# A change to a kernel

A Trainium2 kernel in Tile. Each change is traced through the code before it is run; then its result is given, and at the end why.

## The inputs

From the reference program:

~~~python
D_MODEL = 1024
BATCH = 1
SEQ = 2048
DEPTH = 1
DEC_BATCH = 8
DEC_SEQ = 1
PAST_LEN = 4096
PAGE_SIZE = 128
HEAD_DIM = 64
A_W = D_MODEL // 4
B_W = D_MODEL // 4
C_W = D_MODEL // 2
H_A = A_W // HEAD_DIM
H_C = C_W // HEAD_DIM
IN_W = 2 * A_W + 2 * B_W + 3 * C_W + H_C
CHUNK = 128
CONV_W = 31
FFN_CONV_W = 3
D_FF = ((8 * D_MODEL // 3 + 127) // 128) * 128
Q_BLOCK = 128
SCALE = HEAD_DIM ** -0.5
EPS = 1e-6
FORGET_BIAS = 4.0
kernel_name = 'hybrid_gmlp_conformer_fox_decoder_step'
~~~

The reference program's inputs, by name, type and shape:

~~~text
x_prompt: float32 [1, 2048, 1024]
x_sample: float32 [8, 1, 1024]
cache_k: float32 [1, 320, 128, 8, 64]
cache_v: float32 [1, 320, 128, 8, 64]
cache_logf: float32 [1, 320, 128, 8]
state_conv: float32 [1, 8, 30, 256]
state_ffn_conv: float32 [1, 8, 2, 5632]
page_table: int32 [8, 32]
c_prompt: float32 [1, 1024]
c_sample: float32 [8, 1024]
norm1_g: float32 [1, 1024]
norm2_g: float32 [1, 1024]
w_ada: float32 [1, 1024, 6144]
b_ada: float32 [1, 6144]
w_in: float32 [1, 1024, 2568]
b_forget: float32 [1, 8]
a_ln_g: float32 [1, 256]
a_ln_b: float32 [1, 256]
w_s: float32 [1, 4, 128, 128]
b_s: float32 [1, 4, 128]
conv_w: float32 [1, 31, 256]
conv_b: float32 [1, 256]
conv_ln_g: float32 [1, 256]
conv_ln_b: float32 [1, 256]
mix_g: float32 [1, 1024]
w_out: float32 [1, 1024, 1024]
w_up: float32 [1, 1024, 5632]
ffn_conv_w: float32 [1, 3, 5632]
ffn_conv_b: float32 [1, 5632]
w_down: float32 [1, 2816, 1024]
final_g: float32 [1024]
~~~

## The kernel

This version passes the check below. Parts that the changes do not touch are left out, as marked.

~~~python
from contextlib import ExitStack
import concourse.bass as bass
from concourse import mybir
from concourse.masks import make_identity
F32 = mybir.dt.float32
F32R = mybir.dt.float32r
BF16 = mybir.dt.bfloat16
I32 = mybir.dt.int32
AF = mybir.ActivationFunctionType
ALU = mybir.AluOpType
AX = mybir.AxisListType
PSUM = bass.MemoryType.PSUM
P = 128
D = 1024
KT = D // P
SEQ = 2048
T = 512
NCH = SEQ // T
NB = T // P
NS = 8
IN_W = 2568
OA, OB, OQ, OK, OV = 0, 512, 1024, 1536, 2048
DFF = 2816
NFF = DFF // P
CW = 31
EPS = 1e-6
NEG = -1.0e30
def r(ap):
    return ap.bitcast(F32R)
def f(ap):
    return ap.bitcast(F32)
class Kernel:
    def __init__(self, tc, I, O, stop=None, dbg=None):
        self.tc, self.nc, self.I, self.O = tc, tc.nc, I, O
        self.dbg = dbg or {}
        with ExitStack() as ctx:
            self.const = ctx.enter_context(tc.tile_pool(name="const", bufs=1))
            self.small = ctx.enter_context(tc.tile_pool(name="small", bufs=3))
            self.ps = ctx.enter_context(tc.tile_pool(name="ps", bufs=1, space=PSUM))
            self.scratch()
            with ExitStack() as c1:
                self.local = c1.enter_context(tc.tile_pool(name="local", bufs=1))
# ... lines 43 to 56 left out
    def acc(self):
        return self.ps.tile([P, 2, 512], F32, name="acc", bufs=3)
    def misc(self):
        return self.ps.tile([P, 512], F32, name="misc", bufs=2)
    def rstd(self, out, ssq, n):
        nc = self.nc
        nc.vector.tensor_scalar(out=out, in0=ssq, scalar1=1.0 / n, scalar2=EPS, op0=ALU.mult, op1=ALU.add)
        rows, cols = out.shape
        nc.gpsimd.tensor_tensor(out=out, in0=out, in1=self.mhalf[:rows, :].broadcast_to([rows, cols]), op=ALU.pow)
    def mm3(self, out, lh, ll, rh, rl, start, stop):
        nc = self.nc
        nc.tensor.matmul(out, lhsT=lh, rhs=rh, start=start, stop=False)
        nc.tensor.matmul(out, lhsT=lh, rhs=rl, start=False, stop=False)
        nc.tensor.matmul(out, lhsT=ll, rhs=rh, start=False, stop=stop)
# ... lines 71 to 88 left out
        self.zs_d = d([NS, IN_W], F32, name="zs_d")
    def constants(self):
        nc, I, const = self.nc, self.I, self.const
        self.ident = const.tile([P, P], F32, name="ident")
        make_identity(nc, self.ident)
        self.mhalf = const.tile([P, 1], F32, name="mhalf")
        nc.vector.memset(self.mhalf, -0.5)
        self.ones = const.tile([P, P], F32, name="ones")
        nc.vector.memset(self.ones, 1.0)
        self.tri = self.local.tile([P, P], F32, name="tri")
        nc.gpsimd.affine_select(out=self.tri, in_=self.ones, pattern=[[1, P]], compare_op=ALU.is_ge, fill=0.0,
                                base=0, channel_multiplier=-1)
        self.sel = const.tile([P, NS], F32, name="sel")
# ... lines 102 to 104 left out
        self.pv = const.tile([P, 32], F32, name="pv")
        self.convw = self.local.tile([P, 2, CW], F32, name="convw")
        self.wsT = self.local.tile([P, 4, P], F32, name="wsT")
        with self.tc.tile_pool(name="ld", bufs=1) as ld:
            rows = ld.tile([32, P], F32, name="rows")
# ... lines 110 to 118 left out
            cw = ld.tile([CW, 256], F32, name="cw")
# ... lines 120 to 124 left out
            ws = ld.tile([P, 4, P], F32, name="ws")
# ... lines 126 to 129 left out
            wst = ld.tile([P, 4, P], F32, name="wst")
# ... lines 131 to 133 left out
        self.bc = self.local.tile([P, 4, 256], F32, name="bc")
        for i, n in enumerate(("a_ln_g", "a_ln_b", "conv_ln_g", "conv_ln_b")):
            nc.sync.dma_start(out=self.bc[:, i, :], in_=I[n].partition_broadcast(P))
        self.bf = const.tile([P, 8], F32, name="bf")
        nc.sync.dma_start(out=self.bf, in_=I["b_forget"].partition_broadcast(P))
    def phase0(self, ctx):
        nc, I, tc, const = self.nc, self.I, self.tc, self.const
        self.modT = const.tile([P, 48, 9], F32, name="modT")
        self.csT = self.local.tile([P, KT, 32], F32, name="csT")
        pool = ctx.enter_context(tc.tile_pool(name="p0", bufs=1))
        c = pool.tile([9, D], F32, name="c")
        nc.sync.dma_start(out=c[0:8, :], in_=I["c_sample"])
        nc.sync.dma_start(out=c[8:9, :], in_=I["c_prompt"])
        cs = pool.tile([9, D], F32, name="cs")
        nc.scalar.activation(out=cs, in_=c, func=AF.Silu)
        nc.vector.memset(self.csT, 0.0)
        ps = self.misc()
# ... lines 151 to 153 left out
        wp = ctx.enter_context(tc.tile_pool(name="wada", bufs=4))
        def piece(k):
            w = wp.tile([P, 4, 512], F32, name="wada")
            nc.sync.dma_start(out=w, in_=I["w_ada"][k * P:(k + 1) * P, 0:2048].rearrange("p (j n) -> p j n", j=4))
            return [w[:, j, :] for j in range(4)]
        for _ in self.ada(0, pool, piece):
            pass
        self.s1 = const.tile([P, KT, 9], F32, name="s1")
        nc.vector.scalar_tensor_tensor(out=self.s1, in0=self.modT[:, 8:16, :], scalar=1.0,
                                       in1=self.pv[:, 0:8].unsqueeze(2).broadcast_to([P, KT, 9]), op0=ALU.add, op1=ALU.mult)
    def ada(self, g, pool, piece):
        nc, I = self.nc, self.I
        bias = pool.tile([P, 512], F32, name="ada_b")
        nc.gpsimd.memset(bias, 0.0)
        for j in range(4):
            nc.sync.dma_start(out=bias[32 * j:32 * j + 9, :],
                              in_=I["b_ada"][:, 2048 * g + 512 * j:2048 * g + 512 * (j + 1)].partition_broadcast(9))
        ps = self.misc()
        for k in range(KT):
            ws = piece(k)
            for j in range(4):
                nc.tensor.matmul(ps[32 * j:32 * (j + 1), :], lhsT=self.csT[:, k, :], rhs=ws[j], start=k == 0, stop=k == KT - 1)
            yield
        mod = pool.tile([P, 512], F32, name="ada_m")
        nc.vector.tensor_tensor(out=mod, in0=ps, in1=bias, op=ALU.add)
        for j in range(4):
            nc.sync.dma_start(out=self.mod_d[:, 2048 * g + 512 * j:2048 * g + 512 * (j + 1)], in_=mod[32 * j:32 * j + 9, :])
        pt = self.misc()
        for t in range(4):
            nc.tensor.transpose(pt[:, t * P:(t + 1) * P], mod[:, t * P:(t + 1) * P], self.ident)
        for j in range(4):
            nc.vector.tensor_copy(out=self.modT[:, 16 * g + 4 * j:16 * g + 4 * (j + 1), :],
                                  in_=pt.rearrange("p (t c) -> p t c", t=4)[:, :, 32 * j:32 * j + 9])
        yield
    def phase1(self, ctx):
        nc, I, tc, const = self.nc, self.I, self.tc, self.const
        self.p1 = ctx.enter_context(tc.tile_pool(name="p1", bufs=2))
        self.wp = ctx.enter_context(tc.tile_pool(name="w1", bufs=8))
        self.carry = self.local.tile([P, 8], F32, name="carry")
        nc.vector.memset(self.carry, 0.0)
        self.halo = self.local.tile([P, 2, CW - 1], F32, name="halo")
        nc.vector.memset(self.halo, 0.0)
        self.hsT = None
        h = self.norm1(0)
        for _ in h:
            pass
        self.norm_sample()
        ada = self.ada_rest()
        self.tasks = []
        for c in range(NCH):
            hh, hl = self.hT
            nxt = self.norm1(c + 1) if c + 1 < NCH else iter(())
            steps = [("gate", 0), ("a", 0), ("A", 0), ("A", 1), ("k", 0), ("q", 0), ("k", 1), ("q", 1), ("v", 0), ("v", 1)]
            for n, (kind, i) in enumerate(steps):
                self.group(c, kind, i, hh, hl)
                self.advance()
                if n >= 2:
                    next(nxt, None)
                if c in (1, 2):
                    next(ada, None)
            for _ in nxt:
                pass
        while self.tasks:
            self.advance()
        for _ in ada:
            pass
    def later(self, gen, delay=0):
        self.tasks.append([gen, delay])
    def advance(self):
        for t in list(self.tasks):
            if t[1] > 0:
                t[1] -= 1
                continue
            try:
                t[1] = next(t[0]) or 0
            except StopIteration:
                self.tasks.remove(t)
    def ada_rest(self):
        for g in (1, 2):
            def piece(k):
                ws = []
                for j in range(4):
                    w = self.wp.tile([P, 2, 260], F32, name="raw", bufs=4)
                    w = w.rearrange("p a b -> p (a b)")[:, 0:512]
                    c0 = 2048 * g + 512 * j
                    self.nc.sync.dma_start(out=w, in_=self.I["w_ada"][k * P:(k + 1) * P, c0:c0 + 512])
                    ws.append(w)
                return ws
            yield from self.ada(g, self.p1, piece)
    def norm1(self, c):
        nc, I = self.nc, self.I
        p1 = self.p1
        ssq = self.small.tile([P, NB], F32, name="ssq")
        xs = []
        for b in range(NB):
            x = p1.tile([P, D], F32, name="x", bufs=4)
            t0 = c * T + b * P
            nc.sync.dma_start(out=x, in_=I["x_prompt"][t0:t0 + P, :])
            junk = p1.tile([P, D], BF16, name="junk", bufs=1)
            nc.scalar.activation(out=junk, in_=x, func=AF.Square, accum_out=ssq[:, b:b + 1])
            xs.append(x)
        rs = self.small.tile([P, NB], F32, name="rs")
        self.rstd(rs, ssq, D)
        yield
        for b in range(NB):
            nc.vector.tensor_scalar(out=xs[b], in0=xs[b], scalar1=rs[:, b:b + 1], scalar2=None, op0=ALU.mult)
        hh = p1.tile([P, KT, T], F32R, name="hh")
        hl = p1.tile([P, KT, T], F32R, name="hl")
        for k2 in range(KT // 2):
            ps = self.acc()
            for k in range(2):
                for b in range(NB):
                    kk = 2 * k2 + k
                    nc.tensor.transpose(ps[:, k, b * P:(b + 1) * P], xs[b][:, kk * P:(kk + 1) * P], self.ident)
            for k in range(2):
                self.modulate(ps[:, k, :], hh[:, 2 * k2 + k, :], hl[:, 2 * k2 + k, :],
                              self.s1[:, 2 * k2 + k, 8:9], self.modT[:, 2 * k2 + k, 8:9], p1)
            yield
        self.hT = hh, hl
    def modulate(self, ps, hi, lo, scale, shift, pool):
        nc = self.nc
        h = pool.tile([P, T], F32, name="hmod", bufs=2)
        nc.scalar.activation(out=h, in_=ps, func=AF.Identity, bias=shift, scale=scale)
        nc.scalar.copy(out=hi, in_=h)
        nc.vector.tensor_tensor(out=lo, in0=h, in1=f(hi), op=ALU.subtract)
    def norm_sample(self):
        nc, I = self.nc, self.I
        xs = self.p1.tile([NS, D], F32, name="xs", tag="t4", bufs=6)
        nc.sync.dma_start(out=xs, in_=I["x_sample"])
        self.hsT = self.const.tile([P, KT, 32], F32, name="hsT")
        self.sample_h(xs, self.s1, self.modT[:, 0:8, :], self.p1)
    def sample_h(self, x, s, shift, pool):
        nc = self.nc
        junk = pool.tile([P, D], BF16, name="junk", bufs=1)[0:NS, :]
        ssq = self.small.tile([NS, 1], F32, name="ssq_s")
        nc.scalar.activation(out=junk, in_=x, func=AF.Square, accum_out=ssq)
        rs = self.small.tile([NS, 1], F32, name="rs_s")
        self.rstd(rs, ssq, D)
        xn = pool.tile([NS, D], F32, name="xn_s", tag="t4", bufs=6 if pool is self.p1 else 1)
        nc.vector.tensor_scalar(out=xn, in0=x, scalar1=rs, scalar2=None, op0=ALU.mult)
        ps = self.misc()
        for k in range(KT):
            nc.tensor.transpose(ps[:, NS * k:NS * (k + 1)], xn[:, k * P:(k + 1) * P], self.ident[:NS, :NS])
        nc.vector.memset(self.hsT, 0.0)
        v = self.hsT[:, :, 0:NS]
        nc.vector.tensor_tensor(out=v, in0=ps[:, 0:KT * NS].rearrange("p (k s) -> p k s", s=NS), in1=s[:, :, 0:NS], op=ALU.mult)
        nc.vector.tensor_tensor(out=v, in0=v, in1=shift[:, :, 0:NS], op=ALU.add)
    def weights(self, w, c0, n, sample=None):
        nc = self.nc
        hi, lo = [], []
        for k2 in range(KT // 2):
            raw = self.wp.tile([P, 2, 260], F32, name="raw", bufs=4)
            nc.sync.dma_start(out=raw[:, :, 0:n], in_=w[2 * k2 * P:2 * (k2 + 1) * P, c0:c0 + n].rearrange("(k p) n -> p k n", p=P))
            wh = self.wp.tile([P, 2, 260], F32R, name="wh")
            wl = self.wp.tile([P, 2, 260], F32R, name="wl")
            nc.scalar.copy(out=wh[:, :, 0:n], in_=raw[:, :, 0:n])
            nc.gpsimd.tensor_tensor(out=wl[:, :, 0:n], in0=raw[:, :, 0:n], in1=f(wh[:, :, 0:n]), op=ALU.subtract)
            for k in range(2):
                hi.append(wh[:, k, 0:n])
                lo.append(wl[:, k, 0:n])
                if sample is not None:
                    kk = 2 * k2 + k
                    j = kk % 4
                    nc.tensor.matmul(sample[32 * j:32 * (j + 1), 0:n], lhsT=self.hsT[:, kk, :], rhs=raw[:, k, 0:n],
                                     start=kk < 4, stop=kk >= 4)
        return hi, lo
    def group(self, c, kind, i, hh, hl):
        nc = self.nc
        n = 260 if kind == "v" else 256
        c0 = {"k": OK, "q": OQ, "v": OV, "gate": OB + 256, "a": OB, "A": OA}[kind] + i * n
        smp = self.misc() if c == 0 else None
        wh, wl = self.weights(self.I["w_in"], c0, n, smp)
        if c == 0:
            part = self.p1.tile([P, 260], F32, name="part", bufs=1)
            nc.scalar.copy(out=part[:, 0:n], in_=smp[:, 0:n])
            ps = self.misc()
            nc.tensor.matmul(ps[0:NS, 0:n], lhsT=self.sel, rhs=part[:, 0:n], start=True, stop=True)
            zs = self.p1.tile([NS, 260], F32, name="zs", bufs=1)
            nc.scalar.copy(out=zs[:, 0:n], in_=ps[0:NS, 0:n])
            nc.sync.dma_start(out=self.zs_d[:, c0:c0 + n], in_=zs[:, 0:n])
        if kind in ("k", "q", "gate", "a"):
            ps = self.acc()
            for m in range(2):
                for k in range(KT):
                    self.mm3(ps[:, m, :], wh[k][:, m * P:(m + 1) * P], wl[k][:, m * P:(m + 1) * P], hh[:, k, :], hl[:, k, :],
                             k == 0, k == KT - 1)
            getattr(self, "end_" + kind)(c, i, ps)
        elif kind == "A":
            ps = self.acc()
            v = ps.rearrange("p a (b n) -> p (a b) n", n=256)
            for b in range(NB):
                for k in range(KT):
                    bs = slice(b * P, (b + 1) * P)
                    self.mm3(v[:, b, :], hh[:, k, bs], hl[:, k, bs], wh[k], wl[k], k == 0, k == KT - 1)
            self.end_A(c, i, v)
        else:
            for b2 in range(NB // 2):
                ps = self.acc()
                for b in range(2):
                    bs = slice((2 * b2 + b) * P, (2 * b2 + b + 1) * P)
                    for k in range(KT):
                        self.mm3(ps[:, b, 0:n], hh[:, k, bs], hl[:, k, bs], wh[k], wl[k], k == 0, k == KT - 1)
                self.end_v(c, i, b2, ps)
    def split_out(self, ps, scale, dh, dl, rows, cols):
        nc = self.nc
        hi = self.p1.tile([P, 2, T], F32R, name="sp_h", tag="sp", bufs=3)
        lo = self.p1.tile([P, 2, T], F32R, name="sp_l", tag="sp", bufs=3)
        nc.scalar.activation(out=hi, in_=ps, func=AF.Copy, scale=scale)
        nc.vector.scalar_tensor_tensor(out=lo, in0=ps, scalar=scale, in1=f(hi), op0=ALU.mult, op1=ALU.subtract)
        for src, dst in ((hi, dh), (lo, dl)):
            nc.sync.dma_start(out=dst[rows, cols].rearrange("(m p) t -> p m t", p=P), in_=f(src))
    def end_q(self, c, i, ps):
        self.split_out(ps, 0.125, self.qh_d, self.ql_d, slice(256 * i, 256 * (i + 1)), slice(c * T, (c + 1) * T))
    def end_k(self, c, i, ps):
        nc = self.nc
        kf = self.p1.tile([P, 2, T], F32, name="sig", tag="t4", bufs=6)
        nc.scalar.copy(out=kf, in_=ps)
        self.split_out(ps, 1.0, self.kh_d, self.kl_d, slice(256 * i, 256 * (i + 1)), slice(c * T, (c + 1) * T))
        pt = self.acc().rearrange("p a (b n) -> p (a b) n", n=256)
        for b in range(NB):
            for m in range(2):
                nc.tensor.transpose(pt[:, b, m * P:(m + 1) * P], kf[:, m, b * P:(b + 1) * P], self.ident)
        kt = self.p1.tile([P, NB, 256], F32, name="kt", tag="t4", bufs=6)
        nc.vector.tensor_copy(out=kt, in_=pt)
        nc.sync.dma_start(out=self.O[2][c * T:(c + 1) * T, 256 * i:256 * (i + 1)].rearrange("(b p) n -> p b n", p=P), in_=kt)
    def end_v(self, c, i, b2, ps):
        nc = self.nc
        if b2 == 0 and i == 0:
            self.lf_raw = self.p1.tile([P, NB, 8], F32, name="lf_raw")
        n = 260 if i == 0 else 252
        vt = self.p1.tile([P, 2, 260], F32, name="vt")
        nc.vector.tensor_copy(out=vt[:, :, 0:n], in_=ps[:, :, 0:n])
# ... lines 386 to 388 left out
        if i == 1:
            nc.vector.tensor_tensor(out=self.lf_raw[:, 2 * b2:2 * b2 + 2, :], in0=ps[:, :, 252:260],
                                    in1=self.bf.unsqueeze(1).broadcast_to([P, 2, 8]), op=ALU.add)
            if b2 == 1:
                self.end_logf(c)
    def log_sigmoid(self, out, x, pool):
        nc = self.nc
        sh = list(x.shape)
        w = [pool.tile([P] + sh[1:], F32, name=f"ls{i}", bufs=1)[:sh[0]] for i in range(4)]
        u, s, s2, a = w
        nc.vector.tensor_scalar(out=a, in0=x, scalar1=-1.0, scalar2=None, op0=ALU.mult)
        nc.vector.tensor_tensor(out=a, in0=a, in1=x, op=ALU.min)
        nc.scalar.activation(out=u, in_=a, func=AF.Exp)
        nc.vector.tensor_scalar(out=s2, in0=u, scalar1=2.0, scalar2=None, op0=ALU.add)
        nc.vector.reciprocal(out=s, in_=s2)
        nc.vector.tensor_tensor(out=s, in0=s, in1=u, op=ALU.mult)
        nc.vector.tensor_tensor(out=s2, in0=s, in1=s, op=ALU.mult)
        n = 9
        nc.vector.memset(a, 1.0 / (2 * n + 1))
        for i in range(n - 1, -1, -1):
            nc.vector.tensor_tensor(out=a, in0=a, in1=s2, op=ALU.mult)
            nc.vector.tensor_scalar(out=a, in0=a, scalar1=1.0 / (2 * i + 1), scalar2=None, op0=ALU.add)
        nc.vector.tensor_tensor(out=a, in0=a, in1=s, op=ALU.mult)
        nc.vector.tensor_scalar(out=u, in0=x, scalar1=0.0, scalar2=None, op0=ALU.min)
        nc.vector.scalar_tensor_tensor(out=out, in0=a, scalar=-2.0, in1=u, op0=ALU.mult, op1=ALU.add)
    def end_logf(self, c):
        nc = self.nc
        lf = self.p1.tile([P, NB, 8], F32, name="lf")
        self.log_sigmoid(lf, self.lf_raw, self.p1)
        nc.sync.dma_start(out=self.O[4][c * T:(c + 1) * T, :].rearrange("(b p) h -> p b h", p=P), in_=lf)
        lf2 = lf.rearrange("p b h -> p (b h)")
        ps = self.misc()
        nc.tensor.matmul(ps[:, 0:32], lhsT=self.tri, rhs=lf2, start=True, stop=True)
        nc.tensor.matmul(ps[:, 32:64], lhsT=self.ones, rhs=lf2, start=True, stop=True)
        cum = self.p1.tile([P, NB, 8], F32, name="cum")
        for b in range(NB):
            nc.vector.tensor_tensor(out=cum[:, b, :], in0=ps[:, 8 * b:8 * b + 8], in1=self.carry, op=ALU.add)
            nc.vector.tensor_tensor(out=self.carry, in0=ps[:, 32 + 8 * b:40 + 8 * b], in1=self.carry, op=ALU.add)
        pt = self.misc()
        nc.tensor.transpose(pt[0:32, 0:P], cum.rearrange("p b h -> p (b h)"), self.ident)
        hi = self.p1.tile([32, P], F32R, name="cumh")
        lo = self.p1.tile([32, P], F32R, name="cuml")
        nc.scalar.activation(out=hi, in_=pt[0:32, 0:P], func=AF.Copy, scale=-1.0)
        nc.vector.scalar_tensor_tensor(out=lo, in0=pt[0:32, 0:P], scalar=-1.0, in1=f(hi), op0=ALU.mult, op1=ALU.subtract)
        for src, dst in ((hi, self.ch_d), (lo, self.cl_d)):
            for b in range(NB):
                nc.sync.dma_start(out=dst[:, c * T + b * P:c * T + (b + 1) * P], in_=f(src[8 * b:8 * b + 8, :]))
    def end_gate(self, c, i, ps):
        self.sig = self.p1.tile([P, 2, T], F32, name="sig", tag="t4", bufs=6)
        self.nc.scalar.activation(out=self.sig, in_=ps, func=AF.Sigmoid)
    def end_a(self, c, i, ps):
        nc, p1 = self.nc, self.p1
        glu = p1.tile([P, 2, T + CW - 1], F32, name="glu", bufs=1)
        nc.vector.tensor_copy(out=glu[:, :, 0:CW - 1], in_=self.halo)
        nc.vector.tensor_tensor(out=glu[:, :, CW - 1:], in0=ps, in1=self.sig, op=ALU.mult)
        nc.vector.tensor_copy(out=self.halo, in_=glu[:, :, T:])
        self.later(self.conv(c, glu), 1)
    def conv(self, c, glu):
        nc, p1 = self.nc, self.p1
        y = p1.tile([P, 2, T], F32, name="cv", bufs=1)
# ... lines 449 to 460 left out
        if c == NCH - 1:
# ... lines 462 to 464 left out
            cp = p1.tile([CW - 1, 256], F32, name="cp", bufs=1)
# ... lines 466 to 468 left out
        ps = self.acc().rearrange("p a (b n) -> p (a b) n", n=256)
# ... lines 470 to 472 left out
        t = p1.tile([P, NB, 256], F32, name="yb", tag="t4", bufs=6)
# ... lines 474 to 478 left out
    def layer_norm(self, out, x, nb, g, b):
        nc = self.nc
        rows = out.shape[0]
        mv = self.small.tile([P, nb, 2], F32, name=f"mv{nb}")[:rows]
        for i in range(nb):
            st = self.small.tile([P, 6], F32, name="bn")[:rows]
            nc.vector.bn_stats(out=st, in_=x[:, i, :])
            nc.vector.bn_aggr(out=mv[:, i, :], in_=st)
        rs = self.small.tile([P, nb], F32, name=f"lrs{nb}")[:rows]
# ... lines 488 to 494 left out
    def rms_scale(self, y):
        nc, p1 = self.nc, self.p1
        ssq = self.small.tile([P, NB], F32, name="ssq")
        for b in range(NB):
            junk = p1.tile([P, D], BF16, name="junk", bufs=1)
            nc.scalar.activation(out=junk[:, 0:256], in_=y[:, b, :], func=AF.Square, accum_out=ssq[:, b:b + 1])
        rs = self.small.tile([P, NB], F32, name="rs")
        self.rstd(rs, ssq, 256)
        for b in range(NB):
            nc.vector.tensor_scalar(out=y[:, b, :], in0=y[:, b, :], scalar1=rs[:, b:b + 1], scalar2=None, op0=ALU.mult)
    def rms_split(self, c, y, k0):
        nc, p1 = self.nc, self.p1
        ps = self.acc()
# ... lines 508 to 510 left out
        hi = p1.tile([P, 2, T], F32R, name="sp_h", tag="sp", bufs=3)
        lo = p1.tile([P, 2, T], F32R, name="sp_l", tag="sp", bufs=3)
# ... lines 513 to 518 left out
    def end_A(self, c, i, ps):
        nc, p1 = self.nc, self.p1
        za = p1.tile([P, NB, 256], F32, name="za", tag="t4", bufs=6)
        nc.scalar.activation(out=za, in_=ps, func=AF.Gelu)
        if i == 0:
            self.u = za
            return
        vl = p1.tile([P, NB, 256], F32, name="vl", tag="t4", bufs=6)
        self.layer_norm(vl, za, NB, self.bc[:, 0, :], self.bc[:, 1, :])
        self.later(self.gating(c, self.u, vl), 1)
    def gating(self, c, u, vl):
        nc = self.nc
        pg = self.acc().rearrange("p a (b n) -> p (a b) n", n=256)
        ya = self.p1.tile([P, NB, 256], F32, name="ya", tag="t4", bufs=6)
        for h in range(4):
            nc.tensor.matmul(pg[:, h, :], lhsT=self.wsT[:, h, :], rhs=vl[:, :, 64 * h:64 * (h + 1)], start=True, stop=True)
            nc.vector.scalar_tensor_tensor(out=ya[:, :, 64 * h:64 * (h + 1)], in0=pg[:, h, :].rearrange("p (b d) -> p b d", d=64),
                                           scalar=self.pv[:, 26 + h:27 + h], in1=u[:, :, 64 * h:64 * (h + 1)],
                                           op0=ALU.add, op1=ALU.mult)
        self.rms_scale(ya)
        yield 1
        self.rms_split(c, ya, 0)
    def phase2(self, ctx):
        nc, tc = self.nc, self.tc
        self.p2 = ctx.enter_context(tc.tile_pool(name="p2", bufs=2))
        kq = ctx.enter_context(tc.tile_pool(name="kq", bufs=1))
        self.identb = kq.tile([P, P], BF16, name="identb")
        nc.vector.tensor_copy(out=self.identb, in_=self.ident)
        self.mask = kq.tile([P, 2, P], BF16, name="mask")
# ... lines 548 to 553 left out
        for s in range(4):
            t = [kq.tile([P, SEQ], F32, name=f"{n}_{s}") for n in ("k1", "q1", "k2", "q2")]
# ... lines 556 to 570 left out
        k1, q1, k2, q2 = self.kq[h % 4]
# ... lines 572 to 581 left out
    def rows_pair(self, p):
        for h in (2 * p, 2 * p + 1):
            self.load_head(h)
        for h in (2 * p, 2 * p + 1):
            yield from self.rows(h)
    def rows(self, h):
        nc = self.nc
        k1, q1, k2, q2 = self.kq[h % 4]
        nm = self.p2.tile([P, 16, 2], F32, name="nm")
        l = self.p2.tile([P, 16, 2], F32, name="l")
        nc.gpsimd.memset(nm[:, 0:8, 1], -NEG)
        nc.gpsimd.memset(l[:, 0:8, 1], 0.0)
        for qb in range(SEQ // P):
            qs = slice(qb * P, (qb + 1) * P)
            for u in range((qb + 8) // 8):
# ... lines 597 to 609 left out
                junk = self.p2.tile([P, 1024], BF16, name="pj")
                nc.scalar.activation(out=junk[:, 0:n], in_=flat, func=AF.Exp, bias=nm[:, qb, u:u + 1], accum_out=l[:, qb, u:u + 1])
                yield
        m = self.p2.tile([P, 16], F32, name="m")
# ... lines 614 to 617 left out
        ls = self.p2.tile([P, 16], F32, name="lsum")
# ... lines 619 to 624 left out
        hi = self.p2.tile([16, P], F32R, name="r_h")
        lo = self.p2.tile([16, P], F32R, name="r_l")
        nc.scalar.copy(out=hi, in_=pt[0:16, 0:P])
# ... lines 628 to 632 left out
    def attend(self, p, nxt):
        nc, p2 = self.nc, self.p2
        heads = [self.kq[(2 * p + i) % 4] for i in range(2)]
        v = p2.tile([P, 16, P], F32, name="v")
# ... lines 637 to 641 left out
        def finish(c, kb, pt, pv, off):
            last = kb == NB * (c + 1) - 1
            for i in range(2):
                nc.tensor.matmul(pv[64 * i:64 * (i + 1), off:], lhsT=v[:, kb, 64 * i:64 * (i + 1)], rhs=pt[:, i, 0:T - off],
                                 start=kb == 0, stop=last)
            if last:
                y = p2.tile([P, T], F32, name="ycv")
                nc.vector.tensor_copy(out=y, in_=pv)
                nc.sync.dma_start(out=self.yc_d[:, p, c * T:(c + 1) * T], in_=y)
        for c, kb in blocks:
# ... lines 652 to 666 left out
            pt = p2.tile([P, 2, T], F32, name="pt", bufs=3)
# ... lines 668 to 677 left out
        for _ in nxt:
            pass
    def bg(self, n=1):
        for _ in range(n):
            if next(self.sample_units, None) is None:
                return
    def sample(self):
        with self.tc.tile_pool(name="sp", bufs=1, side="right") as self.sp:
            yield from self.sample_attention()
        self.sq_guard = self.tc.tile_pool(name="sq", bufs=1, side="right")
        self.sq = self.sq_guard.__enter__()
        yield from self.sample_rows()
    def sample_attention(self):
        nc, I, sp = self.nc, self.I, self.sp
        NP = 32
        zc = slice(OQ, OQ + 512)
        pi = sp.tile([1, NS * NP], I32, name="pi")
        nc.sync.dma_start(out=pi, in_=I["page_table"])
        pr = sp.tile([P, 2], I32, name="pr")
# ... lines 697 to 699 left out
        S = sp.tile([P, NS, 36, 8], F32, name="S")
        nc.gpsimd.memset(S[:, :, NP:, :], NEG)
        lfs = sp.tile([NS, 8], F32, name="lfs")
        nc.sync.dma_start(out=lfs, in_=self.zs_d[:, OV + 512:OV + 520])
        nc.vector.tensor_tensor(out=lfs, in0=lfs, in1=self.bf[0:NS, :], op=ALU.add)
        lf = sp.tile([NS, 8], F32, name="lfo")
# ... lines 706 to 708 left out
        own = sp.tile([P, P], F32, name="own", tag="pg", bufs=2)
        later = sp.tile([P, P], F32, name="later")
# ... lines 711 to 716 left out
        row = sp.tile([NS, 2, P], F32, name="row")
# ... lines 718 to 721 left out
        tri2 = sp.tile([P, P], F32, name="tri2")
# ... lines 723 to 725 left out
        for g in range(2):
            lfr = sp.tile([P, P + 1, 8], F32, name="lfr", tag="pg", bufs=2)
            nc.gpsimd.indirect_dma_start(out=lfr.rearrange("p t h -> p (t h)")[:, 0:8 * P], out_offset=None, in_=I["cache_logf"],
                                         in_offset=bass.IndirectOffsetOnAxis(ap=pr[:, g:g + 1], axis=0))
            tot = sp.tile([P, 8], F32, name="tot")
# ... lines 731 to 737 left out
            for hh in range(2):
# ... lines 739 to 741 left out
                lt = sp.tile([P, 512], F32, name="lt", tag="qb", bufs=2)
# ... lines 743 to 750 left out
        qk = sp.tile([NS, 2, 512], F32, name="qk", tag="pg", bufs=2)
        nc.sync.dma_start(out=qk, in_=self.zs_d[:, OQ:OQ + 1024].rearrange("s (a n) -> s a n", a=2))
        nc.vector.tensor_tensor(out=qk[:, 0, :], in0=qk[:, 0, :], in1=qk[:, 1, :], op=ALU.mult)
        sself = sp.tile([NS, 8], F32, name="sself")
# ... lines 755 to 759 left out
        pm = sp.tile([P, 8], F32, name="pm")
# ... lines 761 to 766 left out
        def load(cache, s, g):
            t = sp.tile([P, 4, 512], F32, name="pg", bufs=2)
            for j in range(4):
                i = s * NP + 4 * g + j
                reg = nc.sync.value_load(pi[0:1, i:i + 1], min_val=0, max_val=319)
                nc.sync.dma_start(out=t[:, j, :], in_=cache[bass.ds(reg, 1), :, :].rearrange("o s d -> (o s) d"))
            return t
        units = [(s, g) for s in range(NS) for g in range(NP // 4)]
        def query(s):
            qb = sp.tile([P, 512], F32, name="qb", bufs=2)
            nc.sync.dma_start(out=qb, in_=self.zs_d[s:s + 1, zc].partition_broadcast(P))
            return qb
        qs = {0: query(0)}
        kt = {0: load(ck, *units[0])}
        for n, (s, g) in enumerate(units):
# ... lines 782 to 786 left out
            red = sp.tile([P, 32], F32, name="red", bufs=2)
# ... lines 788 to 798 left out
        for s in range(NS):
            Ss = S[:, s, :, :]
            mx = sp.tile([P, 8], F32, name="mx", bufs=2)
# ... lines 802 to 805 left out
            m8 = sp.tile([8, 1], F32, name="m8", bufs=2)
            nc.vector.tensor_reduce(out=m8, in_=pt[0:8, 0:P], axis=AX.X, op=ALU.max)
            dg = sp.tile([8, 8], F32, name="dg", bufs=2)
# ... lines 809 to 814 left out
            lsum = sp.tile([P, 8], F32, name="lsum", bufs=2)
# ... lines 816 to 819 left out
            mk = sp.tile([P, 8], F32, name="mk", bufs=2)
            nc.vector.reciprocal(out=mk, in_=pl[:, 0:8])
            nc.vector.tensor_tensor(out=mk, in0=mk, in1=pm, op=ALU.mult)
            vs = sp.tile([1, 512], F32, name="vs", bufs=1)
# ... lines 824 to 837 left out
            t = sp.tile([P, 512], F32, name="ot", tag="qb", bufs=2)
# ... lines 839 to 843 left out
            o = sp.tile([1, 512], F32, name="oo", tag="vs", bufs=1)
# ... lines 845 to 847 left out
    def sample_rows(self):
        nc, I, pool = self.nc, self.I, self.sq
        row = lambda name, n=256: pool.tile([NS, 1, n], F32, name=name)
        bc = lambda ap: ap.partition_broadcast(NS)
        za, zb = (pool.tile([NS, 2, 256], F32, name=n, tag="r2", bufs=2) for n in ("za_s", "zb_s"))
        w0 = pool.tile([NS, 2, 4], F32, name="w0_s")
# ... lines 854 to 857 left out
        lnp = pool.tile([NS, 4, 256], F32, name="lnp", tag="r4")
        for i, n in enumerate(("a_ln_g", "a_ln_b", "conv_ln_g", "conv_ln_b")):
            nc.sync.dma_start(out=lnp[:, i, :], in_=bc(I[n]))
        st = pool.tile([P, CW, 16], F32, name="st_s", tag="q2", bufs=2)
        cw = pool.tile([P, CW, 16], F32, name="cw_s", tag="q2", bufs=2)
# ... lines 863 to 868 left out
        ys = pool.tile([NS, D], F32, name="ys", tag="xs")
        nc.sync.dma_start(out=ys[:, 512:], in_=self.ysc_d)
        rows = pool.tile([P, 6, P], F32, name="rows", tag="t4")
# ... lines 872 to 893 left out
        self.sst = pool.tile([P, 2 * 2 * NFF * NS], F32, name="sst")
        self.ups = pool.tile([P, 2 * NFF, NS], F32, name="ups")
# ... lines 896 to 903 left out
        cs = pool.tile([P, 16], F32, name="cs_s")
# ... lines 905 to 913 left out
        mg = pool.tile([NS, D], F32, name="mg_s", tag="r4")
# ... lines 915 to 917 left out
        ssq = pool.tile([NS, 4], F32, name="ssq_y")
        for i, (a, n) in enumerate(((0, 256), (256, 256), (512, 512))):
            junk = pool.tile([P, D], BF16, name="junk")
            nc.scalar.activation(out=junk[0:NS, 0:n], in_=ys[:, a:a + n], func=AF.Square, accum_out=ssq[:, i:i + 1])
            rs = pool.tile([NS, 1], F32, name="rs_y", bufs=2)
# ... lines 923 to 926 left out
        ps = self.misc()
# ... lines 928 to 930 left out
        self.xs = pool.tile([NS, D], F32, name="xs")
        nc.sync.dma_start(out=self.xs, in_=I["x_sample"])
        yield 1
    def sample_sum(self, ps, n, pool):
        nc = self.nc
        part = pool.tile([P, 512], F32, name="part", tag="r2", bufs=2)
        nc.scalar.copy(out=part[:, 0:n], in_=ps[:, 0:n])
        o = self.misc()
        nc.tensor.matmul(o[0:NS, 0:n], lhsT=self.sel, rhs=part[:, 0:n], start=True, stop=True)
        return o[0:NS, 0:n]
    def sample_gate(self, ns, g):
        t = self.sq.tile([NS, 512], F32, name="gp", tag="q2", bufs=2)
        self.nc.sync.dma_start(out=t, in_=self.mod_d[0:8, (2 + 3 * g) * D + ns.start:(2 + 3 * g) * D + ns.stop])
        return t
    def sample_add(self, ps, ns, gate, pool):
        nc = self.nc
        o = self.sample_sum(ps, 512, pool)
        t = pool.tile([NS, 512], F32, name="sgt", tag="q2", bufs=2)
        nc.vector.tensor_tensor(out=t, in0=o, in1=gate, op=ALU.mult)
        nc.vector.tensor_tensor(out=self.xs[:, ns], in0=self.xs[:, ns], in1=t, op=ALU.add)
    def sample_ffn(self, n, tiles, pool):
# ... lines 952 to 954 left out
        y = pool.tile([P, 2, 8, NS], F32, name="sy")[:, :, 0:m, :]
        t = pool.tile([P, 2, 8, NS], F32, name="st2")[:, :, 0:m, :]
# ... lines 957 to 965 left out
        a = pool.tile([P, 8, 32], F32, name="asT")
# ... lines 967 to 969 left out
    def sample_end(self, fg):
        nc, pool = self.nc, self.sq
        ssq = pool.tile([NS, 1], F32, name="ssq_e")
        junk = pool.tile([P, D], BF16, name="junk", bufs=1)
        nc.scalar.activation(out=junk[0:NS, :], in_=self.xs, func=AF.Square, accum_out=ssq)
        rs = pool.tile([NS, 1], F32, name="rs_e")
# ... lines 976 to 978 left out
        for j in range(0, 2 * NFF, 16):
# ... lines 980 to 982 left out
            o = pool.tile([P, P], F32, name="uso", bufs=2)
            nc.scalar.copy(out=o[0:m * NS, :], in_=pt[0:m * NS, 0:P])
            nc.sync.dma_start(out=self.O[11][:, 1, j * P:(j + m) * P].rearrange("s (j p) -> j s p", p=P), in_=o[0:m * NS, :])
    def phase3(self, ctx):
        nc, I, tc, const = self.nc, self.I, self.tc, self.const
        p3 = self.p3 = ctx.enter_context(tc.tile_pool(name="p3", bufs=1))
        self.w3 = ctx.enter_context(tc.tile_pool(name="w3", bufs=4))
        self.gate = p3.tile([P, 2, D], F32, name="gate")
        for i, o in enumerate((2, 5)):
            nc.sync.dma_start(out=self.gate[:, i, :], in_=self.mod_d[8:9, o * D:(o + 1) * D].partition_broadcast(P))
        self.s2 = p3.tile([P, KT, 9], F32, name="s2")
        nc.vector.scalar_tensor_tensor(out=self.s2, in0=self.modT[:, 32:40, :], scalar=1.0,
                                       in1=self.pv[:, 8:16].unsqueeze(2).broadcast_to([P, KT, 9]), op0=ALU.add, op1=ALU.mult)
        self.fw = p3.tile([P, 4, 2 * NFF], F32, name="fw")
        rows = p3.tile([2 * NFF, 4, P], F32, name="rows", tag="wk", bufs=6)
        nc.sync.dma_start(out=rows[:, 0:3, :], in_=I["ffn_conv_w"].rearrange("(j n) p -> n j p", j=3))
        nc.sync.dma_start(out=rows[:, 3, :], in_=I["ffn_conv_b"])
        ps = self.misc()
# ... lines 1001 to 1003 left out
        self.upc = p3.tile([P, 2 * NFF, 2], F32, name="upc")
        nc.vector.memset(self.upc, 0.0)
        parts = [range(0, 6), range(6, 12), range(12, 18), range(18, 22)]
        for _ in self.norm_c():
# ... lines 1008 to 1025 left out
        o = p3.tile([4 * NFF, P], F32, name="upo", tag="wk", bufs=6)
# ... lines 1027 to 1029 left out
    def norm_c(self):
        nc, p3 = self.nc, self.p3
        for c in range(NCH):
            cs = slice(c * T, (c + 1) * T)
            ys, sq = [], None
            for i in range(2):
                y = p3.tile([P, 2, T], F32, name="ycl", tag="wk", bufs=6)
                nc.sync.dma_start(out=y, in_=self.yc_d[:, 2 * i:2 * i + 2, cs])
                q = p3.tile([P, 2, T], F32, name="ysq", tag="wk", bufs=6)
# ... lines 1039 to 1046 left out
            rs = p3.tile([P, T], F32, name="rsc", tag="t", bufs=2)
# ... lines 1048 to 1050 left out
            for i in range(2):
                y = ys[i]
                hi = self.w3.tile([P, 2, T], F32R, name="wh")
                lo = self.w3.tile([P, 2, T], F32R, name="wl")
# ... lines 1055 to 1062 left out
    def split_w(self, src, a, n):
        nc = self.nc
        raw = self.w3.tile([P, a, n], F32, name="raw", bufs=3)
        nc.sync.dma_start(out=raw, in_=src)
        wh = self.w3.tile([P, a, n], F32R, name="wh")
        wl = self.w3.tile([P, a, n], F32R, name="wl")
        nc.scalar.copy(out=wh, in_=raw)
        nc.gpsimd.tensor_tensor(out=wl, in0=raw, in1=f(wh), op=ALU.subtract)
        return raw, wh, wl
    def w_out(self, c):
# ... lines 1073 to 1075 left out
        for b in range(NB):
            x = p3.tile([P, D], F32, name="x1", tag="wk", bufs=6)
            nc.sync.dma_start(out=x, in_=self.I["x_prompt"][c * T + b * P:c * T + (b + 1) * P, :])
            self.x1.append(x)
        for half in range(2):
# ... lines 1081 to 1084 left out
            for k2 in range(KT // 2):
                self.bg()
                raw, wh, wl = self.split_w(self.I["w_out"][2 * k2 * P:2 * (k2 + 1) * P, ns].rearrange("(k p) n -> p k n", p=P), 2, 512)
                for k in range(2):
                    yh = p3.tile([P, T], F32, name="yh", bufs=2)
                    yl = p3.tile([P, T], F32, name="yl", bufs=2)
# ... lines 1091 to 1102 left out
            for b2 in range(2):
                t = p3.tile([P, 2, 512], F32, name="t", bufs=2)
# ... lines 1105 to 1108 left out
    def norm2(self, c):
        nc, p3 = self.nc, self.p3
        hh = p3.tile([P, KT, T], F32R, name="hh")
        hl = p3.tile([P, KT, T], F32R, name="hl")
        ssq = self.small.tile([P, NB], F32, name="ssq")
        rs = self.small.tile([P, NB], F32, name="rs")
        for b in range(NB):
            x = self.x1[b]
            nc.sync.dma_start(out=self.x1_d[c * T + b * P:c * T + (b + 1) * P, :], in_=x)
            junk = p3.tile([P, D], BF16, name="junk", bufs=1)
# ... lines 1119 to 1124 left out
            h = p3.tile([P, KT, P], F32, name="h2", tag="t", bufs=2)
# ... lines 1126 to 1131 left out
    def up(self, c, tiles):
        nc, p3 = self.nc, self.p3
        hh, hl = self.h2
        out = []
        for j in tiles:
# ... lines 1137 to 1146 left out
            if c == NCH - 1:
# ... lines 1148 to 1153 left out
                part = self.sq.tile([P, 512], F32, name="part", tag="r2", bufs=2)
# ... lines 1155 to 1159 left out
            ub = p3.tile([P, 2, T + 2], F32, name="ub", tag="wk", bufs=6)
# ... lines 1161 to 1164 left out
            y = p3.tile([P, 2, T], F32, name="uy", tag="wk", bufs=6)
# ... lines 1166 to 1174 left out
            ah = p3.tile([P, T], F32R, name="ah", bufs=6)
            al = p3.tile([P, T], F32R, name="al", bufs=6)
# ... lines 1177 to 1180 left out
    def down(self, c, n, tiles, a):
        nc, p3 = self.nc, self.p3
        if n == 0:
            self.xa = p3.tile([P, NB, D], F32, name="xa")
# ... lines 1185 to 1187 left out
        for half in range(2):
# ... lines 1189 to 1208 left out
            for b2 in range(2):
                t = p3.tile([P, 2, 512], F32, name="t", bufs=2)
# ... lines 1211 to 1213 left out
    def final(self, c):
        nc, p3 = self.nc, self.p3
        fg = p3.tile([P, D], F32, name="fg", tag="wk", bufs=6)
        nc.sync.dma_start(out=fg, in_=self.I["final_g"].partition_broadcast(P))
        ssq = self.small.tile([P, NB], F32, name="ssq")
        rs = self.small.tile([P, NB], F32, name="rs")
        for b in range(NB):
            junk = p3.tile([P, D], BF16, name="junk", bufs=1)
            nc.scalar.activation(out=junk, in_=self.xa[:, b, :], func=AF.Square, accum_out=ssq[:, b:b + 1])
        self.rstd(rs, ssq, D)
        for b in range(NB):
            t = p3.tile([P, D], F32, name="t", bufs=2)
# ... lines 1226 to 1229 left out
OUT_SHAPES = [(SEQ, D), (NS, D), (SEQ, 512), (SEQ, 512), (SEQ, 8), (CW - 1, 256), (2, 2 * DFF),
              (NS, 512), (NS, 512), (NS, 8), (NS, CW - 1, 256), (NS, 2, 2 * DFF), (NS, 256)]
def layouts(inputs):
    import numpy as np
    a = {k: np.ascontiguousarray(v) for k, v in inputs.items()}
    s = {
        "x_prompt": (SEQ, D), "x_sample": (NS, D), "cache_k": (-1, 512), "cache_v": (-1, 512), "cache_logf": (-1, 1024),
        "state_conv": (NS, CW - 1, 256), "state_ffn_conv": (NS, 2, 2 * DFF), "page_table": (1, 256),
        "norm1_g": (8, P), "norm2_g": (8, P), "w_ada": (D, 6 * D), "b_ada": (1, 6 * D), "w_in": (D, IN_W), "b_forget": (1, 8),
        "a_ln_g": (1, 256), "a_ln_b": (1, 256), "w_s": (4, P, P), "b_s": (4, P), "conv_w": (CW, 256), "conv_b": (2, P),
        "conv_ln_g": (1, 256), "conv_ln_b": (1, 256), "mix_g": (8, P), "w_out": (D, D), "w_up": (D, 2 * DFF),
        "ffn_conv_w": (3 * 2 * NFF, P), "ffn_conv_b": (2 * NFF, P), "w_down": (DFF, D), "final_g": (1, D),
    }
    return {k: v.reshape(s[k]) if k in s else v for k, v in a.items()}
def kernel(**inputs):
# ... lines 1245 to 1249 left out
    ins = {k[3:]: nc.dram_tensor(k, v.shape, mybir.dt.from_np(v.dtype), kind="ExternalInput").ap() for k, v in arrays.items()}
    outs = [nc.dram_tensor(f"out_{i}", s, F32, kind="ExternalOutput").ap() for i, s in enumerate(OUT_SHAPES)]
# ... lines 1252 to 1258 left out
~~~

## The check

Each version is built for the chip and then run in the instruction-level simulator with its race detector on. The run must end, and the outputs must be finite and agree with the reference within bounds. A version can fail by a data race, a semaphore race, a deadlock, NaN or inf, wrong values, a read of memory that it has not written, or a refusal by the build. The simulator fills memory that was never written with NaN and refuses most reads of bytes that still belong to an earlier tile. Tile gives a tile its slot at its first write; tiles of one tag take their slots in the order in which the code first writes them, while other ready work may be reordered; a deadlock over slots is found when the kernel is built. The race detector takes semaphore waits and drains, with what follows from them, as order. Queue order serves between TensorE's matmuls and transposes, except in the row-tile case below; on another engine it does not order a compute instruction's write after an earlier compute instruction's read, whatever the distance. It also counts as data races, when nothing orders them, two engines on one PSUM bank and 32-partition quadrant, reads included; two matmuls from different row tiles of one tiling mode into one bank and quadrant; and two Pool instructions in which different Q7 cores both read or both write the same 16 partitions, the cores being counted from each operand's start partition. A wait on an engine's compute instruction covers its earlier compute instructions. Most reads of SBUF or PSUM bytes last written under another tensor's name are refused, padding included.

## Change 1, to the kernel above

~~~diff
--- before.py
+++ after.py
@@ -163,7 +163,7 @@
                                        in1=self.pv[:, 0:8].unsqueeze(2).broadcast_to([P, KT, 9]), op0=ALU.add, op1=ALU.mult)
     def ada(self, g, pool, piece):
         nc, I = self.nc, self.I
-        bias = pool.tile([P, 512], F32, name="ada_b")
+        bias = pool.tile([P, 512], F32, name="ada_b", bufs=1)
         nc.gpsimd.memset(bias, 0.0)
         for j in range(4):
             nc.sync.dma_start(out=bias[32 * j:32 * j + 9, :],
@@ -174,7 +174,7 @@
             for j in range(4):
                 nc.tensor.matmul(ps[32 * j:32 * (j + 1), :], lhsT=self.csT[:, k, :], rhs=ws[j], start=k == 0, stop=k == KT - 1)
             yield
-        mod = pool.tile([P, 512], F32, name="ada_m")
+        mod = pool.tile([P, 512], F32, name="ada_m", bufs=1)
         nc.vector.tensor_tensor(out=mod, in0=ps, in1=bias, op=ALU.add)
         for j in range(4):
             nc.sync.dma_start(out=self.mod_d[:, 2048 * g + 512 * j:2048 * g + 512 * (j + 1)], in_=mod[32 * j:32 * j + 9, :])
@@ -193,26 +193,40 @@
         nc.vector.memset(self.carry, 0.0)
         self.halo = self.local.tile([P, 2, CW - 1], F32, name="halo")
         nc.vector.memset(self.halo, 0.0)
-        self.hsT = None
+        self.tasks = []
+        order = [("gate", 0), ("a", 0), ("A", 0), ("A", 1), ("v", 0), ("v", 1), ("k", 0), ("q", 0), ("k", 1), ("q", 1)]
+        steps = [(c, n, kind, i) for c in range(NCH) for n, (kind, i) in enumerate(order)]
+        raws, split = {}, {}
+        def columns(kind, i):
+            n = 260 if kind == "v" else 256
+            return {"k": OK, "q": OQ, "v": OV, "gate": OB + 256, "a": OB, "A": OA}[kind] + i * n, n
+        def ahead(t):
+            if t < len(steps):
+                c, _, kind, i = steps[t]
+                split[t] = self.split1(raws.pop(t), c == 0, *columns(kind, i))
+            if t + 1 < len(steps):
+                raws[t + 1] = self.load1(*columns(*steps[t + 1][2:]))
+        raws[0] = self.load1(*columns(*order[0]))
         h = self.norm1(0)
         for _ in h:
             pass
         self.norm_sample()
+        ahead(0)
         ada = self.ada_rest()
-        self.tasks = []
-        for c in range(NCH):
-            hh, hl = self.hT
-            nxt = self.norm1(c + 1) if c + 1 < NCH else iter(())
-            steps = [("gate", 0), ("a", 0), ("A", 0), ("A", 1), ("k", 0), ("q", 0), ("k", 1), ("q", 1), ("v", 0), ("v", 1)]
-            for n, (kind, i) in enumerate(steps):
-                self.group(c, kind, i, hh, hl)
-                self.advance()
-                if n >= 2:
-                    next(nxt, None)
-                if c in (1, 2):
-                    next(ada, None)
-            for _ in nxt:
-                pass
+        for t, (c, n, kind, i) in enumerate(steps):
+            if n == 0:
+                hh, hl = self.hT
+                nxt = self.norm1(c + 1) if c + 1 < NCH else iter(())
+            ahead(t + 1)
+            self.group(c, kind, i, columns(kind, i)[1], split.pop(t), hh, hl)
+            self.advance()
+            if n >= 2:
+                next(nxt, None)
+            if c in (1, 2):
+                next(ada, None)
+            if n == len(order) - 1:
+                for _ in nxt:
+                    pass
         while self.tasks:
             self.advance()
         for _ in ada:
@@ -229,17 +243,25 @@
             except StopIteration:
                 self.tasks.remove(t)
     def ada_rest(self):
+        def load(g, k):
+            ws = []
+            for j in range(4):
+                w = self.p1.tile([P, 512], F32, name="wada", bufs=4)
+                c0 = 2048 * g + 512 * j
+                self.nc.sync.dma_start(out=w, in_=self.I["w_ada"][k * P:(k + 1) * P, c0:c0 + 512])
+                ws.append(w)
+            return ws
+        ready = [load(1, 0)]
+        yield
         for g in (1, 2):
             def piece(k):
-                ws = []
-                for j in range(4):
-                    w = self.wp.tile([P, 2, 260], F32, name="raw", bufs=4)
-                    w = w.rearrange("p a b -> p (a b)")[:, 0:512]
-                    c0 = 2048 * g + 512 * j
-                    self.nc.sync.dma_start(out=w, in_=self.I["w_ada"][k * P:(k + 1) * P, c0:c0 + 512])
-                    ws.append(w)
-                return ws
-            yield from self.ada(g, self.p1, piece)
+                return ready.pop()
+            for k, _ in enumerate(self.ada(g, self.p1, piece)):
+                if k < KT - 1:
+                    ready.append(load(g, k + 1))
+                elif k == KT - 1 and g == 1:
+                    ready.append(load(2, 0))
+                yield
     def norm1(self, c):
         nc, I = self.nc, self.I
         p1 = self.p1
@@ -298,12 +320,18 @@
         v = self.hsT[:, :, 0:NS]
         nc.vector.tensor_tensor(out=v, in0=ps[:, 0:KT * NS].rearrange("p (k s) -> p k s", s=NS), in1=s[:, :, 0:NS], op=ALU.mult)
         nc.vector.tensor_tensor(out=v, in0=v, in1=shift[:, :, 0:NS], op=ALU.add)
-    def weights(self, w, c0, n, sample=None):
-        nc = self.nc
-        hi, lo = [], []
+    def load1(self, c0, n):
+        raws = []
         for k2 in range(KT // 2):
             raw = self.wp.tile([P, 2, 260], F32, name="raw", bufs=4)
-            nc.sync.dma_start(out=raw[:, :, 0:n], in_=w[2 * k2 * P:2 * (k2 + 1) * P, c0:c0 + n].rearrange("(k p) n -> p k n", p=P))
+            self.nc.sync.dma_start(out=raw[:, :, 0:n], in_=self.I["w_in"][2 * k2 * P:2 * (k2 + 1) * P, c0:c0 + n].rearrange("(k p) n -> p k n", p=P))
+            raws.append(raw)
+        return raws
+    def split1(self, raws, sample, c0, n):
+        nc = self.nc
+        hi, lo = [], []
+        smp = self.misc() if sample else None
+        for k2, raw in enumerate(raws):
             wh = self.wp.tile([P, 2, 260], F32R, name="wh")
             wl = self.wp.tile([P, 2, 260], F32R, name="wl")
             nc.scalar.copy(out=wh[:, :, 0:n], in_=raw[:, :, 0:n])
@@ -311,26 +339,27 @@
             for k in range(2):
                 hi.append(wh[:, k, 0:n])
                 lo.append(wl[:, k, 0:n])
-                if sample is not None:
+                if sample:
                     kk = 2 * k2 + k
                     j = kk % 4
-                    nc.tensor.matmul(sample[32 * j:32 * (j + 1), 0:n], lhsT=self.hsT[:, kk, :], rhs=raw[:, k, 0:n],
+                    nc.tensor.matmul(smp[32 * j:32 * (j + 1), 0:n], lhsT=self.hsT[:, kk, :], rhs=raw[:, k, 0:n],
                                      start=kk < 4, stop=kk >= 4)
+        if sample:
+            self.later(self.sample_z(smp, c0, n))
         return hi, lo
-    def group(self, c, kind, i, hh, hl):
-        nc = self.nc
-        n = 260 if kind == "v" else 256
-        c0 = {"k": OK, "q": OQ, "v": OV, "gate": OB + 256, "a": OB, "A": OA}[kind] + i * n
-        smp = self.misc() if c == 0 else None
-        wh, wl = self.weights(self.I["w_in"], c0, n, smp)
-        if c == 0:
-            part = self.p1.tile([P, 260], F32, name="part", bufs=1)
-            nc.scalar.copy(out=part[:, 0:n], in_=smp[:, 0:n])
-            ps = self.misc()
-            nc.tensor.matmul(ps[0:NS, 0:n], lhsT=self.sel, rhs=part[:, 0:n], start=True, stop=True)
-            zs = self.p1.tile([NS, 260], F32, name="zs", bufs=1)
-            nc.scalar.copy(out=zs[:, 0:n], in_=ps[0:NS, 0:n])
-            nc.sync.dma_start(out=self.zs_d[:, c0:c0 + n], in_=zs[:, 0:n])
+    def sample_z(self, smp, c0, n):
+        nc = self.nc
+        part = self.p1.tile([P, 260], F32, name="part", bufs=1)
+        nc.scalar.copy(out=part[:, 0:n], in_=smp[:, 0:n])
+        yield
+        ps = self.misc()
+        nc.tensor.matmul(ps[0:NS, 0:n], lhsT=self.sel, rhs=part[:, 0:n], start=True, stop=True)
+        zs = self.p1.tile([NS, 260], F32, name="zs", bufs=1)
+        nc.scalar.copy(out=zs[:, 0:n], in_=ps[0:NS, 0:n])
+        nc.sync.dma_start(out=self.zs_d[:, c0:c0 + n], in_=zs[:, 0:n])
+    def group(self, c, kind, i, n, split, hh, hl):
+        nc = self.nc
+        wh, wl = split
         if kind in ("k", "q", "gate", "a"):
             ps = self.acc()
             for m in range(2):
@@ -369,6 +398,10 @@
         kf = self.p1.tile([P, 2, T], F32, name="sig", tag="t4", bufs=6)
         nc.scalar.copy(out=kf, in_=ps)
         self.split_out(ps, 1.0, self.kh_d, self.kl_d, slice(256 * i, 256 * (i + 1)), slice(c * T, (c + 1) * T))
+        self.later(self.k_rows(c, i, kf))
+    def k_rows(self, c, i, kf):
+        nc = self.nc
+        yield
         pt = self.acc().rearrange("p a (b n) -> p (a b) n", n=256)
         for b in range(NB):
             for m in range(2):
@@ -390,7 +423,7 @@
             nc.vector.tensor_tensor(out=self.lf_raw[:, 2 * b2:2 * b2 + 2, :], in0=ps[:, :, 252:260],
                                     in1=self.bf.unsqueeze(1).broadcast_to([P, 2, 8]), op=ALU.add)
             if b2 == 1:
-                self.end_logf(c)
+                self.later(self.end_logf(c, self.lf_raw))
     def log_sigmoid(self, out, x, pool):
         nc = self.nc
         sh = list(x.shape)
@@ -411,10 +444,11 @@
         nc.vector.tensor_tensor(out=a, in0=a, in1=s, op=ALU.mult)
         nc.vector.tensor_scalar(out=u, in0=x, scalar1=0.0, scalar2=None, op0=ALU.min)
         nc.vector.scalar_tensor_tensor(out=out, in0=a, scalar=-2.0, in1=u, op0=ALU.mult, op1=ALU.add)
-    def end_logf(self, c):
+    def end_logf(self, c, raw):
         nc = self.nc
         lf = self.p1.tile([P, NB, 8], F32, name="lf")
-        self.log_sigmoid(lf, self.lf_raw, self.p1)
+        self.log_sigmoid(lf, raw, self.p1)
+        yield
         nc.sync.dma_start(out=self.O[4][c * T:(c + 1) * T, :].rearrange("(b p) h -> p b h", p=P), in_=lf)
         lf2 = lf.rearrange("p b h -> p (b h)")
         ps = self.misc()
@@ -424,6 +458,7 @@
         for b in range(NB):
             nc.vector.tensor_tensor(out=cum[:, b, :], in0=ps[:, 8 * b:8 * b + 8], in1=self.carry, op=ALU.add)
             nc.vector.tensor_tensor(out=self.carry, in0=ps[:, 32 + 8 * b:40 + 8 * b], in1=self.carry, op=ALU.add)
+        yield
         pt = self.misc()
         nc.tensor.transpose(pt[0:32, 0:P], cum.rearrange("p b h -> p (b h)"), self.ident)
         hi = self.p1.tile([32, P], F32R, name="cumh")
~~~

### Trace

1. The hunks, in order.
- `ada`: tags `ada_b` and `ada_m` go to `bufs=1` (in `p1` they had 2).
- `phase1`: steps flattened to t = 0..39; v moves before k and q; `ahead(t+1)` splits the weights of step t+1 and loads those of t+2 before `group(t)`. Tags `raw` (4), `wh`, `wl` (8 each), `misc` (2).
- `ada_rest`: new tag `wada` in `p1`, `[P, 512]` fp32, `bufs=4`, prefetched by one yield.
- `load1`/`split1`: `weights` cut in two; `smp` (tag `misc`) allocated in `split1`; evacuation deferred to task `sample_z` (`part`, `zs`, a second `misc`).
- `end_k`: transposes deferred to `k_rows` (`acc`, `t4`).
- `end_v`/`end_logf`: deferred task with two yields, two `misc` tiles.

2. `raw`, `wh`, `wl`. `ahead(t+1)` writes split t+1 before `load1` of t+2, so the four `raw` slots are read before their next DMA in code order. `wh` of split t+2 needs the slots of split t, read by `group(t)`, which is written earlier. Eight slots hold two splits of four. `hsT` is written by `norm_sample` before `ahead(0)`. No cycle here.

3. `misc` in chunk 0, two slots. Write S(t) for `smp` of split t, Z(t) for the `ps` of `sample_z`. Z(t) runs one `advance` after the `part` copy.
- Before the loop: `ahead(0)` writes S0. Iteration 0: `ahead(1)` writes S1. Both slots are held. `self.tasks` = [z0, z1].
- `advance` at t=0 runs both tasks' first halves: `nc.scalar.copy(out=part[:, 0:n], in_=smp[:, 0:n])` for z0 (part0), then for z1 (part1).

4. `part` has `bufs=1`. Does part1 wait on a reader that can run? part0's reader is `nc.tensor.matmul(ps[0:NS, 0:n], lhsT=self.sel, rhs=part[:, 0:n], ...)`, the first write of Z0, written in the `advance` at t=1. Before it, iteration 1 calls `ahead(2)`, which writes S2. First-write order of `misc` in the code: S0, S1, S2, Z0, Z1, S3, Z2, ...
- The part0 copy releases S0; S2 takes that slot, being first in order.
- Z0 needs a slot; the two are held by S1 and S2.
- S1 is released by the part1 copy, which needs the single `part` slot, released only by Z0's matmul.
- S2 is released by the part2 copy, which comes after part1 in the order of tag `part`.

5. Testing the cycle once more against the lines. `self.later(self.sample_z(smp, c0, n))` has delay 0, and `ahead(0)` and `ahead(1)` both run before the first `self.advance()`; `norm1` and `norm_sample` do not call `advance`. `advance` does `t[1] = next(t[0]) or 0` on each task, so z0 stops at `yield` and z1 writes part1 in the same call. At t=1 `ahead(t + 1)` precedes `self.group` and `self.advance()`, and `c == 0` for step 2, so `smp = self.misc()` is written by matmuls before Z0. Could Z0 overtake S2 into the slot S0 freed? Tiles of one tag are first written in code order, and S2 and Z0 share the name `misc`, so it cannot. The cycle stands: Z0 waits for a `misc` slot, S1's slot waits for part1, part1 waits for part0's release, part0 waits for Z0. S2's slot waits for part2, behind part1. No third `misc` slot exists: `bufs=2`. This is a slot deadlock on every schedule, found at build.

6. Steady state, for comparison. At t=1 `advance` runs Z0, Z1, part2; at t=2 S3 is written, then Z2, part3. With one task added per step, S(t+1) and Z(t) share the two slots, and part(t) was copied earlier, freeing S(t). Only the start, with two tasks queued together, closes the cycle.

7. SBUF growth in `p1`. `wada` adds 4 × 2048 = 8192 bytes a partition; `ada_b` and `ada_m` each drop one 2048-byte slot, so the net is +4096 bytes. The total is not formed here: lines of `conv`, `rms_split` and `__init__` are left out. A space refusal stays possible and is not shown.

8. `ada_rest`. Yields: one after `load(1, 0)`, then 9 per g, 19 in all; chunks 1 and 2 give 20 `next` calls. At k=0 `piece` pops load(1,0); after each yield k<7 appends k+1; at k=7, g=1 appends load(2,0); k=8 appends nothing. Each load follows the matmuls that read the previous four `wada` tiles. `bias` of g=2 is written after `mod` of g=1 has read the old one, so one slot serves.

9. `misc` while `ada` holds a slot. `ada`'s `ps` lives for eight steps. In chunk 1, `end_logf` is queued at n=5, writes `ps` at n=6 and `pt` at n=7; `ps` is released by the `cum` and `carry` adds written before `pt`, so one free slot passes between them. `ada`'s `pt` follows `mod`, which frees its `ps`. In chunk 0, n=6 adds the `end_logf` `ps` beside S and Z; each has its readers written straight after it, except S, whose copy follows in the same `advance`.

10. `end_logf(c, self.lf_raw)` passes the tile by argument and reads it in the same step's `advance`. `carry` is updated once per chunk, in order. The final `while self.tasks` drains `k_rows` and `end_logf`.

11. `k_rows` keeps `kf` one step longer in `t4` (6 slots): `kf`, `kt`, and by n≥6 possibly `yb`. The yields of `conv` are left out, so its `t4` lifetimes cannot be counted; nothing printed exceeds six.

12. Weighing. The cycle of steps 4 and 5 rests on printed lines only (`part` `bufs=1`, `misc` `bufs=2`, the order S2 before Z0) and is met in the first two steps of chunk 0 when slots are assigned. The 4 KiB growth is only a possible refusal. The forecast is a deadlock over the `misc` and `part` slots, reported by the build.

Verdict before the run: it deadlocks (chance of passing: 7 in 100).

### Result

The version deadlocked.

~~~text
DeadlockException: Deadlock detected!
Tile ada_b_3454 (needed by I-3455, InstMemset from kernel.py::167) is waiting for a slot of tag 'ada_b' (without tag= or offset=, a tile's tag is its name) of pool 'p1' (bufs=1); all of that tag's slots are held by ada_b_2075.
Tile wada_2086 (needed by I-2087, InstDMACopy from kernel.py::251) is waiting for a slot of tag 'wada' (without tag= or offset=, a tile's tag is its name) of pool 'p1' (bufs=4); all of that tag's slots are held by wada_1973, wada_1975, wada_1977, wada_1979.
Tile part_495 (needed by I-496, InstTensorCopy from kernel.py::353) is waiting for a slot of tag 'part' (without tag= or offset=, a tile's tag is its name) of pool 'p1' (bufs=1); all of that tag's slots are held by part_493.
Tile x_2228 (needed by I-2229, InstDMACopy from kernel.py::273) is waiting for a slot of tag 'x' (without tag= or offset=, a tile's tag is its name) of pool 'p1' (bufs=4); all of that tag's slots are held by x_745, x_749, x_753, x_757.
Tile raw_620 (needed by I-621, InstDMACopy from kernel.py::327) is waiting for a slot of tag 'raw' (without tag= or offset=, a tile's tag is its name) of pool 'w1' (bufs=4); all of that tag's slots are held by raw_522, raw_524, raw_526, raw_528.
Tile misc_583 (needed by I-584, InstMatmult from kernel.py::356) is waiting for a slot of tag 'misc' (without tag= or offset=, a tile's tag is its name) of pool 'ps' (bufs=2); all of that tag's slots are held by misc_409, misc_497.
If the tiles on a line above must be live at the same time, raise bufs= for their tag or give some of them another tag.
  line 1287, in kernel: with tile.TileContext(nc) as tc:
~~~

## Trying a fix

Steps 4 and 5 found this cycle. `part_495` (part1) waits for `part_493` (part0), whose reader writes `misc_583` (Z0); `misc_409` and `misc_497` are S1 and S2. The repair must copy part0 before `ahead(1)`, separating the two queued starts and costing no SBUF.

~~~diff
--- before.py
+++ after.py
@@ -213,4 +213,5 @@
         self.norm_sample()
         ahead(0)
+        self.advance()
         ada = self.ada_rest()
         for t, (c, n, kind, i) in enumerate(steps):
~~~

With the extra `advance`, part0 is written first, then S1, Z0, part1, S2, Z1, part2. Each S and Z pair fits the two `misc` slots, and each `part` is read before the next is written, from the first step on. No tile is added. The trace's net 4096 bytes in `p1` and lifetimes in left-out lines of `conv` remain risks that the deadlock may have hidden. Chance of passing: 84 in 100.

The patched version passed the check.

The run confirms that copying part0 before S1 is enough, and that the space and left-out `conv` lifetimes raise no refusal; the patched version was not run on a chip. The patch cures the fault, keeping the prefetch and the deferral; the part0 copy moves to before the loop, and Z0 from t=1 to t=0. "The repair must copy part0 before `ahead(1)`" is too strong: by the printed order, `bufs=2` on `part` would also break the cycle, untried.

## Why change 1 failed

The deciding rule comes from the check's description: tiles of one tag are first written in code order, so Z0 cannot take a `misc` slot ahead of S2. In the original kernel, `group` wrote the `part` copy and the `self.sel` matmul before the next `smp`, so one `part` slot and two `misc` slots sufficed. The `raw`, `x`, `wada` and `ada_b` lines are likely stalls behind the cycle.

On a chip. The build stops while the instructions are being ordered, so no program exists and nothing reaches a chip.

The trace in hindsight. Steps 4 and 5 decided it. Two statements of step 10 are false, without effect on the verdict. `carry` is not updated once per chunk: the loop over `b` in `end_logf` writes it four times, in order. The final `while self.tasks` does not drain `k_rows` and `end_logf`, because in the last chunk `end_logf` ends in the `advance` at n=7 and the second `k_rows` in the `advance` at n=9, both inside the loop. Step 11 left `ya` out of its list: it still holds a `t4` slot when `kf` is written at n=6, until `rms_split` reads it. Step 7 left the space total open because of left-out lines; the patched version keeps the same +4096 bytes and builds, so space was no fault. Step 11 could not count `t4` without the yields of `conv`; the patched version leaves `k_rows` and `conv` unchanged and passes. The trace named no second fault.

To carry over. When the evacuation of a PSUM tile is deferred to a task and its producer is prefetched, list the first writes of each tag in code order from the prologue, where two tasks can be queued before the first `advance`. For every held slot, follow what its releasing reader waits for, through other full tags and through the order of first writes. That reader may wait for a slot of a full tag, as long as the chain does not come back to the slot that it is to release.
